# A change to a kernel

A Trainium2 kernel in raw Bass. Each change is traced through the code before it is run; then its result is given, and at the end why.

## The inputs

From the reference program:

~~~python
D_MODEL = 1024
BATCH = 1
SEQ = 128
DEPTH = 2
DEC_BATCH = 1
DEC_SEQ = 128
PAST_LEN = 128
GRID_W = 64
N_EVEN = (DEPTH + 1) // 2
N_ODD = DEPTH // 2
MLA_HEADS = 8
QK_NOPE = 64
QK_ROPE = 32
QK_HEAD = QK_NOPE + QK_ROPE
V_HEAD = 64
Q_LORA = 256
KV_LORA = 128
ROPE_THETA = 10000.0
MLA_WIDTH = MLA_HEADS * V_HEAD
SC_GROUPS = 8
SC_WIDTH = D_MODEL // 2
SC_KERNEL = 3
IN0_WIDTH = Q_LORA + KV_LORA + QK_ROPE + 3 * SC_WIDTH
IN0_SPLITS = (Q_LORA, Q_LORA + KV_LORA, Q_LORA + KV_LORA + QK_ROPE,
              Q_LORA + KV_LORA + QK_ROPE + SC_WIDTH, Q_LORA + KV_LORA + QK_ROPE + 2 * SC_WIDTH)
CONF_KERNEL = 31
D_FF = 2816
N_EXPERTS = 8
TOP_K = 2
D_FF_EXPERT = 3584
Q_BLOCK = 128
EPS = 1e-6
kernel_name = "hybrid_mla_shortconv_conformer_moe_dit_step"
~~~

The reference program's inputs, by name, type and shape:

~~~text
x_prompt: float32 [1, 128, 1024]
x_sample: float32 [1, 128, 1024]
cache_ckv: float32 [1, 1, 128, 128]
cache_kpe: float32 [1, 1, 128, 32]
c: float32 [1, 1024]
c_ctx: float32 [1024]
ada_w: float32 [2, 1024, 6144]
ada_b: float32 [2, 6144]
norm_mix: float32 [2, 1024]
norm_ffn: float32 [2, 1024]
w_in: float32 [1, 1024, 1952]
q_a_norm: float32 [1, 256]
w_qb: float32 [1, 256, 768]
kv_a_norm: float32 [1, 128]
w_kvb: float32 [1, 128, 1024]
q_norm: float32 [1, 96]
k_norm: float32 [1, 96]
w_sc: float32 [1, 3, 512]
w_o: float32 [1, 1024, 1024]
ffn_gu: float32 [1, 1024, 5632]
ffn_down: float32 [1, 2816, 1024]
conv_pw1: float32 [1, 1024, 2048]
conv_pw1_b: float32 [1, 2048]
conv_dw: float32 [1, 31, 1024]
conv_dw_b: float32 [1, 1024]
conv_ln_g: float32 [1, 1024]
conv_ln_b: float32 [1, 1024]
conv_pw2: float32 [1, 1024, 1024]
conv_pw2_b: float32 [1, 1024]
router: float32 [1, 1024, 8]
moe_gu: float32 [1, 8, 1024, 7168]
moe_down: float32 [1, 8, 3584, 1024]
~~~

## The kernel

This version passes the check below. Parts that the changes do not touch are left out, as marked.

~~~python
import concourse.bass as bass
from concourse import mybir
from contextlib import ExitStack
F32 = mybir.dt.float32
F32R = mybir.dt.float32r
I32 = mybir.dt.int32
ALU = mybir.AluOpType
ACT = mybir.ActivationFunctionType
AX = mybir.AxisListType.X
P = 128
D = 1024
KT = D // P
KH = KT // 2
TILES = 2
TOK = TILES * P
# ... lines 16 to 22 left out
D_FF, D_FFE, EXPERTS = 2816, 3584, 8
# ... lines 24 to 37 left out
C_ID, C_BEFORE, C_ONES, C_IOTA = 0, P, 2 * P, 3 * P
# ... lines 39 to 43 left out
C_END = C_ID32 + CG
# ... lines 45 to 55 left out
NORM_C, LAT_C, HEAD_C = 8, 10, 16
# ... lines 57 to 124 left out
def build(nc, t, outs):
    ctx = ExitStack()
    with ctx:
        def sb(name, shape, dt=F32, where=None):
            return (where or ctx).enter_context(nc.sbuf_tensor(name, shape, dt))
# ... lines 130 to 134 left out
        xT = sb("xT", [P, KT, TOK])
        hid = sb("hid", [P, KT, TOK])
        hidH = sb("hidH", [P, KT, TOK], F32R)
        hidL = sb("hidL", [P, KT, TOK], F32R)
        ph = ExitStack()
# ... lines 140 to 142 left out
        ph = ExitStack()
        vTpad = sb("vTpad", [P, SCC, TILES, P + 2], where=ph)
        ph.close()
        ph = ExitStack()
# ... lines 147 to 149 left out
        ph = ExitStack()
        gate = sb("gate", [P, TILES, D], where=ph)
        xrow = sb("xrow", [P, TILES, D], where=ph)
        tokH = sb("tokH", [P, TILES, D], F32R, where=ph)
        tokL = sb("tokL", [P, TILES, D], F32R, where=ph)
# ... lines 155 to 161 stand in the diff
        rt = sb("rt", [P, 16, TILES, EXPERTS], where=ph)
        ecol = sb("ecol", [P, 4], where=ph)
        gcol = sb("gcol", [P, 4], where=ph)
        flag = sb("flag", [1, 1], I32, where=ph)
        ph.close()
        ph = ExitStack()
# ... lines 168 to 180 left out
        ph = ExitStack()
        act = sb("act", [P, 2, UC, TOK], where=ph)
        ph.close()
        ph = ExitStack()
# ... lines 185 to 188 left out
        ph = ExitStack()
# ... lines 190 to 192 left out
        ph = ExitStack()
# ... lines 194 to 197 left out
        const = sb("const", [P, C_END])
        par = sb("par", [P, NPAR])
        cond = sb("cond", [P, KT, 32])
# ... lines 201 to 207 stand in the diff
        row_index = sb("row_index", [P, 2, TILES], I32)
        gate_d = nc.dram_tensor("gate_rows", (TILES, D), F32).ap()
        rows_d = nc.dram_tensor("expert_rows", (KEPT * P + 1, D), F32).ap()
        conv_d = nc.dram_tensor("conv_rows", (PE_TILES * GROUPS, CG, TILES * UROW), F32).ap()
        bank = ctx.enter_context(nc.psum_tensor("bank", [P, 8, 512], F32))
        ident = const[:, C_ID:C_ID + P]
        ones = const[:, C_ONES:C_ONES + P]
        hid4 = hid[:, :, :].rearrange("p k (t n) -> p k t n", t=TILES)
        xhat = hid[:, :, :].rearrange("p k n -> p (k n)").rearrange("p (t d) -> p t d", t=TILES)
# ... lines 217 to 228 left out
        router_w = pcol("router", (KT, EXPERTS))
        sems = {}
        def S(name):
            if name not in sems:
                sems[name] = ctx.enter_context(nc.semaphore(name))
            return sems[name]
        class Steps:
            def __init__(self, eng):
                self.eng, self.n = eng, {}
            def mark(self, ins, name):
                ins.then_inc(S(name), 1)
                self.n[name] = self.n.get(name, 0) + 1
                return self.n[name]
            def do(self, ins, name):
                self.eng.wait_ge(S(name), self.mark(ins, name))
        def cat(ap):
            return ap.rearrange("p a b -> p (a b)")
# ... lines 246 to 275 left out
            return m // 2, (m % 2) * TOK
        def conv_in(k):
# ... lines 278 to 283 stand in the diff
        @block.sync
        def _(sp):
# ... lines 286 to 326 left out
            for h in range(2):
                sp.dma_start(xT[:, h * KH:(h + 1) * KH, :], t["x"][:, h * KH:(h + 1) * KH, :]).then_inc(S(f"x_in{h}"), 16)
# ... lines 329 to 358 left out
            def write_out(passes):
                for i, (h, tt) in enumerate([(h, tt) for h in range(2) for tt in range(TILES)]):
                    cols = slice(h * 512, (h + 1) * 512)
                    sp.wait_ge(S("y_ready"), 4 * passes + i + 1)
                    sp.dma_start(outs[tt][0][:, cols], xrow[:, tt, cols]).then_inc(S("y_out"), 16)
# ... lines 364 to 383 left out
        def _(pool):
            st = Steps(pool)
            st.do(pool.memset(small[:, 0:8], -0.5), "exponent")
            def inverse_root(c0, cw):
                pool.wait_ge(S("ms_ready"), st.n.get("rstd_ready", 0) + 1)
# ... lines 389 to 427 left out
            st.do(pool.tensor_tensor(pw2_gb[:, :, :], mod[:, 1, 2], par[:, b0:b0 + KT].unsqueeze(2).to_broadcast(
                [P, KT, 2]), ALU.mult), "pw2_bias")
            inverse_root(NORM_C, 2)
            pool.wait_ge(S("ln_low"), KT)
            pool.wait_ge(S("residual"), 8)
            st.mark(pool.tensor_tensor(
                xT[:, :, :].rearrange("p k (t n) -> p (k t) n", t=TILES),
                xT[:, :, :].rearrange("p k (t n) -> p (k t) n", t=TILES),
                cat(pw2_gb[:, :, :]).unsqueeze(2).to_broadcast([P, KT * TILES, P]), ALU.add), "x_biased")
            inverse_root(NORM_C, 2)
            pool.wait_ge(S("gate_row"), 2)
            for half, p0 in enumerate((64, 96)):
                pool.dma_start(gate_d[:, half * 512:(half + 1) * 512], gate_b[p0:p0 + TILES, :]).then_inc(S("gate_kept"), 16)
# ... lines 441 to 448 stand in the diff
            for e in range(KEPT):
                pool.wait_ge(S("out_high"), 2 * e + 2)
# ... lines 451 to 464 left out
        def _(a):
            st = Steps(a)
            a.dma_start(par[:, :], t["params"]).then_inc(S("par_in"), 16)
            a.dma_start(const[:, :], t["table"]).then_inc(S("const_in"), 16)
            a.dma_start(zc[:, 2, :], t["cache_ckv"]).then_inc(S("cache_in"), 16)
            a.dma_start(kpe[:, 2, :], t["cache_kpe"]).then_inc(S("cache_in"), 16)
            def high_part(n, w=PIECE):
# ... lines 472 to 475 left out
                a.activation(high[:, n % SPLITS, 0:w], raw[:, m % RAWS, 0:w], ACT.Copy).then_inc(S("high_ready"), 1)
            def named(*piece):
                high_part(NUM[piece], width(piece))
            def square_pair(i, p):
                if i:
                    a.wait_ge(S("residual"), 4 * (i - 1) + p + 1)
                else:
                    a.wait_ge(S(f"x_in{p // 2}"), 16)
                st.mark(a.activation(hid[:, 2 * p:2 * p + 2, :], xT[:, 2 * p:2 * p + 2, :], ACT.Square), "sq")
            def modulate_latents(i, k):
                l, w = i // 2, i % 2
                a.wait_ge(S("t_ready"), 4 * i + k // 2 + 1)
                if i:
                    a.wait_ge(S("aff_ready"), i)
                else:
                    a.wait_ge(S("aff0_ready"), k // 2 + 1)
                st.mark(a.activation(hid4[:, k, 1, :], hid4[:, k, 1, :], ACT.Identity,
                                     bias=mod[:, l, 3 * w, k, 1:2], scale=aff[:, k, 1:2]), "hid_lat")
            def hidden_high(i, k):
                a.wait_ge(S("hid_ctx"), KT * i + k + 1)
                a.wait_ge(S("hid_lat"), KT * i + k + 1)
# ... lines 497 to 563 left out
            def head_transposes_out(i):
                dst = qT[:, i] if i < 2 else kT[:, i - 2]
                g = COLS["head_gain"][0] + (0, 1, 2, 3, 2)[i]
                for half in range(2):
                    a.wait_ge(S("heads_T"), 2 * i + half + 1)
# ... lines 569 to 681 left out
            for p in range(4):
                a.wait_ge(S("ln_scaled"), p + 1)
                for k in (2 * p, 2 * p + 1):
                    g, b = COLS["ln_g"][0] + k, COLS["ln_b"][0] + k
                    st.mark(a.activation(hid[:, k, :], hid[:, k, :], ACT.Silu, bias=par[:, b:b + 1],
                                         scale=par[:, g:g + 1]), "ln_silu")
                for k in (2 * p, 2 * p + 1):
                    a.wait_ge(S("ln_silu"), k + 1)
                    st.mark(a.activation(hidH[:, k, :], hid[:, k, :], ACT.Copy), "ln_high")
            named("pw2", 1, 0)
            named("pw2", 1, 1)
            def first_expert(kind, u):
                i = NUM_E[(kind, u)]
                n, m = N_DENSE + i, N_SPLIT + i
                a.wait_ge(S(f"raw_in{n % RAWS}"), expert_value(N_DENSE, i)[0])
# ... lines 697 to 721 stand in the diff
                            a.wait_ge(S("gathered"), 8 * q + 4 * part + g + 1)
                            a.activation(cat(dst[:, 2 * g:2 * g + 2, :]), bank[:, (6, 7, 0, 1)[g], :],
                                         ACT.Copy).then_inc(S("slot_ready"), 1)
                def gather_out(e):
                    for part, dst in enumerate((slotH, slotL)):
                        for kh in range(2):
                            i = 2 * part + kh
                            a.wait_ge(S("gathered"), e * 4 + (4 * ge + i + 1))
                            a.activation(dst[:, kh * KH:(kh + 1) * KH, :],
                                         bank[:, (6, 0)[part] + kh, :].rearrange("p (k n) -> p k n", k=KH),
                                         ACT.Copy).then_inc(S("slot_ready"), 1)
                def part(e, kind, u):
# ... lines 734 to 738 left out
                    a.activation(high[:, m % SPLITS, :], raw[:, n % RAWS, :], ACT.Copy).then_inc(S("high_ready"), 1)
# ... lines 740 to 742 left out
                def act_high(e, w):
                    a.wait_ge(S("e_T"), e * UNITS_E + (ge * UNITS_E + w + 1))
                    if w >= 2:
                        a.wait_ge(S("piece_used"), e * PER_E + (split + NUM_E[("d", w - 2)] + 1))
                    a.activation(upH[:, w % 2, :, 0:P], bank[:, 2 + w % 2, 0:UNIT].rearrange(
                        "p (c n) -> p c n", c=UC), ACT.Copy).then_inc(S("e_high"), 1)
                def parts(e, i0, i1, last=True):
                    for i in range(i0, i1):
                        if i < PER_E:
                            part(e, *STREAM_E[i])
                        elif not last:
                            part(e + 1, *STREAM_E[i - PER_E])
                def body(e, last):
                    for u in range(1, UNITS_E):
                        parts(e, ahead(u - 1), ahead(u), last)
                        silu(e, u)
                        act_high(e, u - 1)
                        if u == 5 and (last or passes):
# ... lines 761 to 770 stand in the diff
                        gather_out(e + 1)
                    if not last and not passes and e % 2:
                        pair_gather_out((e + 1) // 2)
                    parts(e, PER_E + 2, PER_E + LEAD - 1, last)
                    for h in range(2):
                        if h:
                            a.wait_ge(S("piece_used"), e * PER_E + (split + PER_E))
                        else:
                            a.wait_ge(S("half_down"), e + (ge + 1))
# ... lines 780 to 785 left out
                        a.activation(dst[:, h * 512:(h + 1) * 512], bank[:, 4 + h, :], ACT.Copy).then_inc(
                            S("out_high"), 1)
# ... lines 788 to 804 stand in the diff
                    st.mark(a.activation(small[:, 2:4], small[:, 0:2], ACT.Exp), "top2_exp")
                    parts(0, 4, LEAD - 1)
# ... lines 807 to 822 left out
        def _(v):
            st = Steps(v)
            def low_part(n, w=PIECE):
                v.wait_ge(S("high_ready"), n + 1)
                v.tensor_tensor(low[:, STREAM[SPLIT[n]] % RAWS, 0:w], raw[:, STREAM[SPLIT[n]] % RAWS, 0:w],
                                high[:, n % SPLITS, 0:w].bitcast(F32), ALU.subtract).then_inc(S("low_ready"), 1)
# ... lines 829 to 838 left out
            def scaled(i, p):
                v.wait_ge(S("bc_ready"), (1, 3, 4, 6)[i])
                st.mark(v.tensor_tensor(hid[:, 2 * p:2 * p + 2, :], xT[:, 2 * p:2 * p + 2, :],
                                        bank[:, 7, TOK:2 * TOK].unsqueeze(1).to_broadcast([P, 2, TOK]), ALU.mult),
                        "t_ready")
# ... lines 844 to 866 left out
            def modulate_context(i, k):
                l, w = i // 2, i % 2
                v.wait_ge(S("t_ready"), 4 * i + k // 2 + 1)
                st.mark(v.tensor_scalar(hid4[:, k, 0, :], hid4[:, k, 0, :], aff[:, k, 0:1], mod[:, l, 3 * w, k, 0:1],
                                        ALU.mult, ALU.add), "hid_ctx")
# ... lines 872 to 920 left out
            def residual(i, between={}):
                l, vec = ((0, 2), (0, 5), (1, 2))[i]
                for p in range(4):
                    if p == 3:
                        squares_added(i + 1, 1)
                        if i != 1:
                            squares_added(i + 1, 2)
                            squares_folded()
                    if p in between:
                        between[p]()
                    pair_done(i, p)
                    for m in (2 * p, 2 * p + 1):
                        b, c0 = pw2_bank(m) if i == 2 else wide_bank(m)
                        for tt in range(TILES):
                            xs = xT[:, m, tt * P:(tt + 1) * P]
                            last = m % 2 and tt == TILES - 1
                            st.mark(v.scalar_tensor_tensor(xs, bank[:, b, c0 + tt * P:c0 + (tt + 1) * P],
                                                           mod[:, l, vec, m, tt:tt + 1], xs, ALU.mult, ALU.add),
                                    "residual" if last else "res_part")
# ... lines 940 to 1025 left out
            def heads_norm(i):
                h = heads_raw[:, i % 2]
                v.wait_ge(S("rstd_ready"), 3 + i)
# ... lines 1029 to 1242 left out
            def first_expert(kind, u):
                i = NUM_E[(kind, u)]
                n, m = N_DENSE + i, N_SPLIT + i
                v.wait_ge(S("high_ready"), m + 1)
                v.tensor_tensor(low[:, n % RAWS, :], raw[:, n % RAWS, :],
# ... lines 1248 to 1292 stand in the diff
                st.do(v.tensor_scalar(rows, rows, -float(KEPT * P + 1), None, ALU.add), "route_part")
                st.do(v.tensor_scalar(kept, r(POS), float(P), None, ALU.is_le), "route_part")
                st.do(v.tensor_tensor(rows, rows, kept, ALU.mult), "route_part")
                st.do(v.memset(rows[:, :, KEPT:EXPERTS], 0.0), "route_part")
                for j, mask in enumerate((MASK1, MASK2)):
                    st.do(v.tensor_tensor(kept, rows, r(mask), ALU.mult), "route_part")
                    st.do(v.tensor_reduce(small[:, 8 + 2 * j:10 + 2 * j], kept, AX, ALU.add), "route_part")
                st.do(v.tensor_scalar(small[:, 8:12], small[:, 8:12], float(KEPT * P), None, ALU.add), "route_part")
                st.do(v.tensor_copy(row_index[:, :, :].rearrange("p j t -> p (j t)"), small[:, 8:12]), "index_ready")
                v.wait_ge(S("top2_exp"), 1)
                st.do(v.tensor_scalar(small[:, 4:6], small[:, 2:4], 1.0, None, ALU.add), "route_part")
                st.do(v.reciprocal(small[:, 4:6], small[:, 4:6]), "route_part")
                st.do(v.tensor_tensor(small[:, 6:8], small[:, 2:4], small[:, 4:6], ALU.mult), "route_part")
                st.do(v.tensor_tensor(r(MASK1), r(MASK1), wide(4), ALU.mult), "route_part")
                st.do(v.tensor_tensor(r(MASK2), r(MASK2), wide(6), ALU.mult), "route_part")
                st.do(v.tensor_tensor(r(G), r(MASK1), r(MASK2), ALU.add), "route_part")
                st.do(v.tensor_copy(route[:, 0:EXPERTS, 2:4].rearrange("p e t -> p t e"), r(G)), "route_part")
                st.do(v.tensor_copy(flag[0:1, 0:1], small[0:1, 14:15]), "flag_ready")
            def experts(first, split, passes):
                ge = passes * EXPERTS
                def pick_of(e):
                    def count(m):
                        return e * 3 + (3 * ge + m)
                    v.tensor_copy(ecol[:, 0:2], route[:, bass.ds(e, 1), 0:2].rearrange("p a b -> p (a b)")
                                  ).then_inc(S("ecol_ready"), 1)
                    v.wait_ge(S("ecol_ready"), count(1))
# ... lines 1319 to 1336 stand in the diff
                    i = NUM_E[(kind, u)]
                    n, m = first + i, split + i
                    v.wait_ge(S("high_ready"), e * PER_E + (m + 1))
                    v.tensor_tensor(low[:, n % RAWS, :], raw[:, n % RAWS, :],
                                    high[:, m % SPLITS, :].bitcast(F32), ALU.subtract).then_inc(S("low_ready"), 1)
                def up(e, u):
                    v.wait_ge(S("e_silu"), e * UNITS_E + (ge * UNITS_E + u + 1))
                    v.tensor_tensor(eact[:, u % 2, :], eact[:, u % 2, :], bank[:, u % 2, UNIT:2 * UNIT],
                                    ALU.mult).then_inc(S("e_act"), 1)
                def act_low(e, w):
                    v.wait_ge(S("e_high"), e * UNITS_E + (ge * UNITS_E + w + 1))
                    v.tensor_tensor(upL[:, w % 2, :, 0:P],
                                    bank[:, 2 + w % 2, 0:UNIT].rearrange("p (c n) -> p c n", c=UC),
                                    upH[:, w % 2, :, 0:P].bitcast(F32), ALU.subtract).then_inc(S("e_low"), 1)
                def parts(e, i0, i1, last=True):
                    for i in range(i0, i1):
                        if i < PER_E:
                            part(e, *STREAM_E[i])
                        elif not last:
                            part(e + 1, *STREAM_E[i - PER_E])
                def body(e, last):
                    for u in range(1, UNITS_E):
                        parts(e, ahead(u - 1), ahead(u), last)
                        up(e, u)
                        act_low(e, u - 1)
                        if u == 5 and not last and passes:
# ... lines 1363 to 1369 stand in the diff
                        if last and not passes and 3 <= u <= 6:
                            kept_experts(u - 3)
# ... lines 1372 to 1382 left out
                    for h in range(2):
                        v.wait_ge(S("out_high"), e * 2 + (2 * ge + h + 1))
                        v.tensor_tensor(outL[:, h * 512:(h + 1) * 512], bank[:, 4 + h, :],
                                        outH[:, h * 512:(h + 1) * 512].bitcast(F32), ALU.subtract).then_inc(
# ... lines 1387 to 1406 left out
                def kept_experts(step):
                    j, tt, add = step // 4, step // 2 % 2, step % 2
                    if step == 0:
                        v.wait_ge(S("gate_in"), 32)
                        v.wait_ge(S("x_row"), TILES)
# ... lines 1412 to 1419 left out
                def earlier_experts(step):
# ... lines 1421 to 1425 left out
                    else:
                        st.do(v.tensor_tensor(xrow[:, tt, :], xrow[:, tt, :], xhat[:, tt, :], ALU.add), "y_gated")
# ... lines 1428 to 1430 left out
                    parts(0, 0, LEAD)
                    up(0, 0)
# ... lines 1433 to 1439 stand in the diff
                    parts(0, LEAD - 1, LEAD)
                    gate_values()
# ... lines 1442 to 1453 left out
        def _(pe):
# ... lines 1455 to 1504 left out
            def tile_sums(src, b, c0, first, last):
                for tt in range(TILES):
                    ins = pe.matmul(bank[:, b, c0 + tt * P:c0 + (tt + 1) * P], src[:, tt * P:(tt + 1) * P], ones,
                                    start=first and tt == 0, stop=last and tt == 1)
                return ins
            def norm_sum(i, p):
# ... lines 1511 to 1517 left out
                for k in ((6, 7) if p == 3 else (0, 1) if p == 1 or i == 0 else (4, 5) if i == 2 else (0,)):
                    ins = tile_sums(hid[:, k, :], 7, 0, k == 0, k == KT - 1)
                if p == 3:
                    st.mark(ins, "norm_sum")
            def broadcast(b, c0, root, n, count):
                pe.wait_ge(S("rstd_ready"), count)
                for i in range(n):
                    last = pe.matmul(bank[:, b, c0 + i * P:c0 + (i + 1) * P],
                                     small[:, root + i:root + i + 1].to_broadcast([P, P]), ident, start=i == 0,
                                     stop=i == n - 1)
                st.mark(last, "bc_ready")
            def spare(b, c0, n):
                for _ in range(n):
                    pe.matmul(bank[:, b, c0:c0 + P], ident, const[:, 0:P], start=True, stop=True)
            def chunk(piece, kk0, out_of, rows, by_tile, after, starts, between={}):
# ... lines 1533 to 1539 left out
                for m, k in order:
                    kk = kk0 + k
# ... lines 1542 to 1554 left out
            def split_ready(i):
                def rows(kk):
                    pe.wait_ge(S("n_low"), KT * i + kk + 1)
# ... lines 1558 to 1627 left out
            def heads_transposed(i, halves=(0, 1)):
                pe.wait_ge(S("heads_normed"), i + 1)
                for half in halves:
                    if i or half:
                        pe.wait_ge(S("heads_out"), 2 * i + half)
# ... lines 1633 to 1725 left out
            def unit_product(piece, kk0, b0, rows):
# ... lines 1727 to 1730 left out
                for k in range(KH):
                    kk = kk0 + k
# ... lines 1733 to 1797 left out
            def ln_sums(ks, first, last):
                for k in ks:
                    ins = pe.matmul(bank[:, 7, 0:TOK], ones, hid[:, k, :], start=first and k == ks[0],
# ... lines 1801 to 1821 left out
            broadcast(5, 0, NORM_C, TILES, 10)
# ... lines 1823 to 1826 left out
            def ln_rows(kk):
                pe.wait_ge(S("ln_low"), kk + 1)
            chunk(("pw2", 0, 0), 0, pw2_out(0), ln_rows, False, {}, 0)
            for kk in range(KH, KT):
                ln_rows(kk)
            ada_sum(5)
# ... lines 1833 to 1861 stand in the diff
                for k in range(KT):
# ... lines 1863 to 1871 stand in the diff
            pe.matmul(bank[:, 6, EXPERTS:2 * EXPERTS], before, rt[:, M, 1], start=False, stop=True)
# ... lines 1873 to 1881 stand in the diff
                    pe.wait_ge(S("pickR_ready"), e + (ge + 1))
                    for part, src in enumerate((tokH, tokL)):
                        if part:
                            pe.wait_ge(S("tok_low"), TILES)
                        for kh in range(2):
                            for k in range(KH):
                                kk = kh * KH + k
                                for tt in range(TILES):
                                    last = pe.matmul(bank[:, (6, 0)[part] + kh, k * P:(k + 1) * P],
# ... lines 1891 to 1896 stand in the diff
                        if part:
                            pe.wait_ge(S("tok_low"), TILES)
                        for g in range(4):
                            if part:
                                pe.wait_ge(S("slot_ready"), 8 * q + g + 1)
                            elif g == 2:
                                pe.wait_ge(S("tok_low"), 1)
                            for k in range(2):
                                kk = 2 * g + k
                                for tt in range(TILES):
                                    last = pe.matmul(bank[:, (6, 7, 0, 1)[g], k * TOK:(k + 1) * TOK],
                                                     src[:, tt, kk * P:(kk + 1) * P], pickR[:, tt, :],
                                                     start=k == 0 and tt == 0, stop=k == 1 and tt == TILES - 1)
                            last.then_inc(S("gathered"), 1)
                def half(e):
# ... lines 1912 to 1923 stand in the diff
                        last.then_inc(S("piece_used"), 1)
                def gate_up_first(e):
                    if passes:
                        pe.wait_ge(S("slot_ready"), e * 4 + (4 * ge + 4))
                    else:
                        pe.wait_ge(S("slot_ready"), 8 * (e // 2) + 8)
                    gate_up(e, 0)
                def e_T(e, u):
                    pe.wait_ge(S("e_act"), e * UNITS_E + (ge * UNITS_E + u + 1))
                    if u >= 2:
                        pe.wait_ge(S("e_low"), e * UNITS_E + (ge * UNITS_E + u - 1))
# ... lines 1935 to 1938 left out
                def e_down(e, u):
                    m = split + NUM_E[("d", u)]
                    ready(e, m)
                    pe.wait_ge(S("e_low"), e * UNITS_E + (ge * UNITS_E + u + 1))
# ... lines 1943 to 1952 left out
                def body(e, last_expert):
                    for u in range(1, UNITS_E):
                        gate_up(e, u)
# ... lines 1956 to 1959 left out
                            pe.wait_ge(S("out_high"), 2 * e)
                        if u >= 2:
# ... lines 1962 to 1968 stand in the diff
                        pe.wait_ge(S("back_ready"), e + 2)
                        gather(e + 1)
                    if not last_expert and not passes and e % 2:
                        pair_gather((e + 1) // 2)
                    e_down(e, UNITS_E - 2)
                    e_down(e, UNITS_E - 1)
                    if not last_expert:
                        gate_up_first(e + 1)
# ... lines 1977 to 1986 left out
                                      start=False, stop=True).then_inc(S("scattered"), 1)
                if passes:
# ... lines 1989 to 1997 stand in the diff
                else:
                    for e in range(EXPERTS - 1):
# ... lines 2000 to 2026 left out
        for tt in range(TILES):
# ... lines 2028 to 2105 left out
~~~

## The check

Each version is built for the chip and then run in the instruction-level simulator with its race detector on. The run must end, and the outputs must be finite and agree with the reference within bounds. A version can fail by a data race, a semaphore race, a deadlock, NaN or inf, wrong values, a read of memory that it has not written, or a refusal by the build. The simulator fills memory that was never written with NaN and refuses most reads of bytes that still belong to an earlier tile. The race detector takes semaphore waits and drains, with what follows from them, as order. Queue order serves between TensorE's matmuls and transposes, except in the row-tile case below; on another engine it does not order a compute instruction's write after an earlier compute instruction's read, whatever the distance. It also counts as data races, when nothing orders them, two engines on one PSUM bank and 32-partition quadrant, reads included; two matmuls from different row tiles of one tiling mode into one bank and quadrant; and two Pool instructions in which different Q7 cores both read or both write the same 16 partitions, the cores being counted from each operand's start partition. A wait on an engine's compute instruction covers its earlier compute instructions. Most reads of SBUF or PSUM bytes last written under another tensor's name are refused, padding included.

## Change 1, to the kernel above

~~~diff
--- before.py
+++ after.py
@@ -155,7 +155,12 @@
         outH = sb("outH", [P, D], F32R, where=ph)
         outL = sb("outL", [P, D], F32R, where=ph)
         eact = sb("eact", [P, 2, UNIT], where=ph)
-        pick = sb("pick", [P, TILES, 2 * P], where=ph)
+        wr = sb("wr", [P, KT, TILES, EXPERTS], where=ph)
+        above = sb("above", [P, TILES, EXPERTS, EXPERTS], where=ph)
+        level = sb("level", [P, TILES, EXPERTS, EXPERTS], where=ph)
+        lower = sb("lower", [P, EXPERTS, EXPERTS], where=ph)
+        shift_w = sb("shift_w", [P, TILES * EXPERTS], where=ph)
+        shift_lg = sb("shift_lg", [P, TILES, EXPERTS], where=ph)
         pickR = sb("pickR", [P, TILES, 2 * P], F32R, where=ph)
         backR = sb("backR", [P, TILES, P], F32R, where=ph)
         route = sb("route", [P, EXPERTS, 4], where=ph)
@@ -201,7 +206,6 @@
         mod = sb("mod", [P, 2, 6, KT, 2])
         aff = sb("aff", [P, KT, 2])
         gate_b = sb("gate_b", [P, 512])
-        lgT = sb("lgT", [EXPERTS, TOK])
         pw2_gb = sb("pw2_gb", [P, KT, 2])
         ada4 = sb("ada4", [P, 512])
         small = sb("small", [P, 160])
@@ -278,6 +282,9 @@
             return uV[:, k] if k < DVE_TILES else uP[:, k - DVE_TILES]
         def conv_tiles(u):
             return max(UC * u, DVE_TILES) - DVE_TILES, UC * (u + 1) - DVE_TILES
+        first_gather = [(part, g) for g in range(4) for part in range(2)]
+        def first_gather_bank(part, g):
+            return g if part else 6 + g % 2
         def kept_rows(e):
             return kept[:, e % 2, :]
         block = ctx.enter_context(nc.Block())
@@ -441,8 +448,7 @@
             pool.wait_ge(S("gate_kept"), 32)
             for tt in range(TILES):
                 pool.dma_start(gate[:, tt, :], gate_d[tt:tt + 1, :].partition_broadcast(P)).then_inc(S("gate_in"), 16)
-            pool.wait_ge(S("tok_T"), TILES)
-            pool.wait_ge(S("logits"), 1)
+            pool.wait_ge(S("tok_T"), 4)
             st.mark(pool.memset(xhat[:, :, :], 0.0), "y_part")
             pool.wait_ge(S("y_part"), 1)
             pool.dma_start(rows_d[KEPT * P:KEPT * P + 1, :], xhat[0:1, 0, :]).then_inc(S("zero_row"), 16)
@@ -697,25 +703,33 @@
                 a.wait_ge(S("piece_used"), m - SPLITS + 1)
                 a.activation(high[:, m % SPLITS, :], raw[:, n % RAWS, :], ACT.Copy).then_inc(S("high_ready"), 1)
             first_expert("a", 0)
+            square_pair(3, 0)
+            square_pair(3, 1)
+            first_expert("b", 0)
+            square_pair(3, 2)
+            square_pair(3, 3)
+            def row_out(tt):
+                a.wait_ge(S("x_T"), tt + 1)
+                st.mark(a.activation(xrow[:, tt, :], cat(bank[:, 4:6, :]), ACT.Copy), "x_row")
+            def token_high(p):
+                a.wait_ge(S("tok_T"), p + 1)
+                st.mark(a.activation(tokH[:, :, 2 * p * P:2 * (p + 1) * P],
+                                     bank[:, p, :].rearrange("p (t n) -> p t n", t=TILES), ACT.Copy), "tok_high")
+            first_expert("a", 1)
+            row_out(0)
             for p in range(4):
-                square_pair(3, p)
-            first_expert("b", 0)
-            for k in range(KT):
-                modulate_latents(3, k)
-            first_expert("a", 1)
-            a.wait_ge(S("logits_T"), 1)
-            st.mark(a.activation(lgT[:, :], bank[0:EXPERTS, 6, 0:TOK], ACT.Copy), "logits_out")
-            for tt in range(TILES):
-                a.wait_ge(S("tok_T"), tt + 1)
-                st.mark(a.activation(tokH[:, tt, :], cat(bank[:, 2 * tt:2 * tt + 2, :]), ACT.Copy), "tok_high")
+                modulate_latents(3, 2 * p)
+                modulate_latents(3, 2 * p + 1)
+                if p:
+                    token_high(p - 1)
+            token_high(3)
             def experts(first, split, passes):
                 ge = passes * EXPERTS
-                def picked(e):
-                    a.wait_ge(S("pick_ready"), e + (ge + 1))
-                    a.activation(pickR[:, :, 0:P], pick[:, :, 0:P], ACT.Copy).then_inc(S("pickR_ready"), 1)
-                def pair_picked(q):
-                    a.wait_ge(S("pick_ready"), 2 * q + 2)
-                    a.activation(pickR[:, :, :], pick[:, :, :], ACT.Copy).then_inc(S("pickR_ready"), 2)
+                def first_gather_out():
+                    for i, (part, g) in enumerate(first_gather):
+                        a.wait_ge(S("gathered"), i + 1)
+                        a.activation(cat((hidH, hidL)[part][:, 2 * g:2 * g + 2, :]),
+                                     bank[:, first_gather_bank(part, g), :], ACT.Copy).then_inc(S("slot_ready"), 1)
                 def pair_gather_out(q):
                     for part, dst in enumerate((hidH, hidL)):
                         for g in range(4):
@@ -761,10 +775,6 @@
                             a.wait_ge(S("back_T"), e + 2 if passes else 1)
                             a.activation(cat(backR[:, :, :]), bank[:, 6, 0:TILES * P], ACT.Copy).then_inc(
                                 S("back_ready"), 1)
-                        if u == 7 and not last and passes:
-                            picked(e + 1)
-                        if u == 7 and not last and not passes and e % 2:
-                            pair_picked((e + 1) // 2)
                     parts(e, ahead(UNITS_E - 1), PER_E + 2, last)
                     act_high(e, UNITS_E - 1)
                     if not last and passes:
@@ -788,17 +798,11 @@
                     if not last:
                         parts(e, PER_E + LEAD - 1, PER_E + LEAD, last)
                         silu(e + 1, 0)
-                def row_out(tt):
-                    a.wait_ge(S("x_T"), tt + 1)
-                    st.mark(a.activation(xrow[:, tt, :], cat(bank[:, 4:6, :]), ACT.Copy), "x_row")
                 if passes:
                     parts(0, 0, LEAD)
-                    picked(0)
                     gather_out(0)
                 else:
-                    pair_picked(0)
-                    row_out(0)
-                    pair_gather_out(0)
+                    first_gather_out()
                     parts(0, 3, 4)
                     row_out(1)
                     a.wait_ge(S("top2_diff"), 1)
@@ -1248,45 +1252,77 @@
                                 high[:, m % SPLITS, :].bitcast(F32), ALU.subtract).then_inc(S("low_ready"), 1)
             first_expert("a", 0)
             gain_scale(3)
+            st.mark(v.tensor_tensor(wr[:, :, :, :], router_w.unsqueeze(2).to_broadcast([P, KT, TILES, EXPERTS]),
+                                    aff[:, :, :].unsqueeze(3).to_broadcast([P, KT, TILES, EXPERTS]), ALU.mult),
+                    "router_ready")
+            st.do(v.tensor_tensor(above[:, :, :, :],
+                                  mod[:, 1, 3].rearrange("p k t -> p t k").unsqueeze(2).to_broadcast(
+                                      [P, TILES, EXPERTS, KT]),
+                                  router_w.rearrange("p k e -> p e k").unsqueeze(1).to_broadcast(
+                                      [P, TILES, EXPERTS, KT]), ALU.mult), "route_part")
+            st.mark(v.tensor_reduce(shift_w[:, :].rearrange("p (t e) -> p t e", t=TILES), above[:, :, :, :], AX, ALU.add),
+                    "router_ready")
+            iota_e = const[:, C_IOTA:C_IOTA + EXPERTS]
+            st.do(v.tensor_tensor(lower[:, :, :], iota_e.unsqueeze(1).to_broadcast([P, EXPERTS, EXPERTS]),
+                                  iota_e.unsqueeze(2).to_broadcast([P, EXPERTS, EXPERTS]), ALU.is_lt), "route_part")
             v.wait_ge(S("x_biased"), 1)
-            residual(2)
+            def shift_read():
+                v.wait_ge(S("shift_T"), 1)
+                st.do(v.tensor_copy(shift_lg[:, :, :], bank[:, 4, 0:TILES * EXPERTS].rearrange(
+                    "p (t e) -> p t e", t=TILES)), "shift_read")
+            residual(2, {2: lambda: first_expert("b", 0), 3: shift_read})
             norm_sums_read(3)
-            for p in range(4):
+            def hidden_pair(p):
                 scaled(3, p)
                 for k in (2 * p, 2 * p + 1):
                     modulate_context(3, k)
-            first_expert("b", 0)
-            LG, M1, EQ, MASK1, LG2, MASK2, G, M, BACK, POS = range(10)
+            LG, CNT, MASK1, LG2, MASK2, G, M, POS = range(8)
             r = lambda i: rt[:, i]
             iota8 = const[:, C_IOTA:C_IOTA + EXPERTS].unsqueeze(1).to_broadcast([P, TILES, EXPERTS])
             def wide(c0):
                 return small[:, c0:c0 + TILES].unsqueeze(2).to_broadcast([P, TILES, EXPERTS])
-            logits = bank[:, 7, 0:TILES * EXPERTS].rearrange("p (t e) -> p t e", t=TILES)
-            iota_back = r(BACK)[:, 0].unsqueeze(1).to_broadcast([P, TILES, EXPERTS])
-            st.do(v.tensor_scalar(r(BACK)[:, 0], const[:, C_IOTA:C_IOTA + EXPERTS], -float(EXPERTS), None, ALU.add),
+            partial = bank[:, 6, 0:TILES * EXPERTS].rearrange("p (t e) -> p t e", t=TILES)
+            v.wait_ge(S("logits"), 1)
+            v.wait_ge(S("rstd_ready"), 11)
+            for tt in range(TILES):
+                st.mark(v.scalar_tensor_tensor(r(LG)[:, tt], partial[:, tt], small[:, NORM_C + tt:NORM_C + tt + 1],
+                                               shift_lg[:, tt], ALU.mult, ALU.add), "route_part")
+            v.wait_ge(S("route_part"), st.n["route_part"])
+            other = r(LG).unsqueeze(2).to_broadcast([P, TILES, EXPERTS, EXPERTS])
+            own = r(LG).unsqueeze(3).to_broadcast([P, TILES, EXPERTS, EXPERTS])
+            st.mark(v.tensor_tensor(level[:, :, :, :], other, own, ALU.is_ge), "route_part")
+            st.mark(v.tensor_tensor(above[:, :, :, :], other, own, ALU.is_gt), "route_part")
+            v.wait_ge(S("route_part"), st.n["route_part"])
+            st.do(v.tensor_tensor(level[:, :, :, :], level[:, :, :, :],
+                                  lower[:, :, :].unsqueeze(1).to_broadcast([P, TILES, EXPERTS, EXPERTS]), ALU.mult),
                   "route_part")
-            def first_of_max(src, c_max, c_idx, out):
-                st.do(v.tensor_reduce(small[:, c_max:c_max + TILES], src, AX, ALU.max), "route_part")
-                st.do(v.tensor_tensor(r(EQ), src, wide(c_max), ALU.is_equal), "route_part")
-                st.do(v.scalar_tensor_tensor(r(EQ), r(EQ), -float(EXPERTS), iota8, ALU.mult, ALU.add), "route_part")
-                st.do(v.tensor_reduce(small[:, c_idx:c_idx + TILES], r(EQ), AX, ALU.min), "route_part")
-                st.do(v.tensor_tensor(r(out), iota_back, wide(c_idx), ALU.is_equal), "route_part")
-            def token_low(tt):
-                v.wait_ge(S("tok_high"), tt + 1)
-                st.mark(v.tensor_tensor(tokL[:, tt, :], cat(bank[:, 2 * tt:2 * tt + 2, :]),
-                                        tokH[:, tt, :].bitcast(F32), ALU.subtract), "tok_low")
-            v.wait_ge(S("logits"), 1)
-            first_of_max(logits, 8, 12, MASK1)
-            st.do(v.scalar_tensor_tensor(r(LG2), r(MASK1), -3.0e38, logits, ALU.mult, ALU.add), "route_part")
-            first_of_max(r(LG2), 10, 12, MASK2)
-            st.do(v.tensor_tensor(r(M), r(MASK1), r(MASK2), ALU.add), "chosen")
-            st.do(v.tensor_tensor(small[:, 0:2], small[:, 10:12], small[:, 8:10], ALU.subtract), "top2_diff")
-            token_low(0)
+            st.mark(v.tensor_tensor(above[:, :, :, :], above[:, :, :, :], level[:, :, :, :], ALU.max), "route_part")
+            scaled(3, 0)
+            v.wait_ge(S("route_part"), st.n["route_part"])
+            st.mark(v.tensor_reduce(r(CNT), above[:, :, :, :], AX, ALU.add), "route_part")
+            modulate_context(3, 0)
+            v.wait_ge(S("route_part"), st.n["route_part"])
+            st.mark(v.tensor_scalar(r(M), r(CNT), 2.0, None, ALU.is_lt), "chosen")
+            modulate_context(3, 1)
+            v.wait_ge(S("chosen"), 1)
+            hidden_pair(1)
+            def token_low(p):
+                v.wait_ge(S("tok_high"), p + 1)
+                st.mark(v.tensor_tensor(tokL[:, :, 2 * p * P:2 * (p + 1) * P],
+                                        bank[:, p, :].rearrange("p (t n) -> p t n", t=TILES),
+                                        tokH[:, :, 2 * p * P:2 * (p + 1) * P].bitcast(F32), ALU.subtract), "tok_low")
             v.wait_ge(S("slots"), 1)
             pos = bank[:, 6, 0:TILES * EXPERTS].rearrange("p (t e) -> p t e", t=TILES)
             st.do(v.scalar_tensor_tensor(r(POS), pos, 1.0, r(M), ALU.add, ALU.mult), "route_part")
             st.do(v.tensor_scalar(route[:, 0:EXPERTS, 0:2].rearrange("p e t -> p t e"), r(POS), -1.0, None, ALU.add),
                   "route_part")
+            def top2_values():
+                st.mark(v.tensor_scalar(r(MASK1), r(CNT), 0.0, None, ALU.is_equal), "route_part")
+                st.mark(v.tensor_scalar(r(MASK2), r(CNT), 1.0, None, ALU.is_equal), "route_part")
+                st.do(v.tensor_reduce(small[:, 8:10], r(LG), AX, ALU.max), "route_part")
+                st.do(v.tensor_tensor(r(LG2), r(LG), r(MASK2), ALU.mult), "route_part")
+                st.do(v.tensor_reduce(small[:, 10:12], r(LG2), AX, ALU.add), "route_part")
+                st.do(v.tensor_tensor(small[:, 0:2], small[:, 10:12], small[:, 8:10], ALU.subtract), "top2_diff")
             def gate_values():
                 rows, kept = rt[:, 10], rt[:, 11]
                 st.do(v.scalar_tensor_tensor(rows, iota8, float(P), r(POS), ALU.mult, ALU.add), "route_part")
@@ -1319,18 +1355,18 @@
                     v.tensor_scalar(ecol[:, 0:2], ecol[:, 0:2], -float(passes * P), None, ALU.add).then_inc(
                         S("ecol_ready"), 1)
                     v.wait_ge(S("ecol_ready"), count(2))
-                    v.tensor_scalar(pick[:, 0, 0:P], const[:, C_IOTA:C_IOTA + P], ecol[:, 0:1], None,
+                    v.tensor_scalar(pickR[:, 0, 0:P], const[:, C_IOTA:C_IOTA + P], ecol[:, 0:1], None,
                                     ALU.is_equal).then_inc(S("ecol_ready"), 1)
-                    v.tensor_scalar(pick[:, 1, 0:P], const[:, C_IOTA:C_IOTA + P], ecol[:, 1:2], None,
-                                    ALU.is_equal).then_inc(S("pick_ready"), 1)
-                    v.wait_ge(S("pick_ready"), e + (ge + 1))
+                    v.tensor_scalar(pickR[:, 1, 0:P], const[:, C_IOTA:C_IOTA + P], ecol[:, 1:2], None,
+                                    ALU.is_equal).then_inc(S("pickR_ready"), 1)
+                    v.wait_ge(S("pickR_ready"), e + (ge + 1))
                 def pick_pair(q):
                     for w in range(2):
                         for tt in range(TILES):
-                            ins = v.tensor_scalar(pick[:, tt, w * P:(w + 1) * P], const[:, C_IOTA:C_IOTA + P],
+                            ins = v.tensor_scalar(pickR[:, tt, w * P:(w + 1) * P], const[:, C_IOTA:C_IOTA + P],
                                                   route[:, 2 * q + w, tt:tt + 1], None, ALU.is_equal)
                             if w and tt:
-                                ins.then_inc(S("pick_ready"), 2)
+                                ins.then_inc(S("pickR_ready"), 2)
                             else:
                                 ins.then_inc(S("ecol_ready"), 2)
                 def part(e, kind, u):
@@ -1363,7 +1399,7 @@
                             v.wait_ge(S("back_T"), e + 2)
                             pick_of(e + 1)
                         if u == 5 and not last and not passes and e % 2:
-                            v.wait_ge(S("pickR_ready"), e + 1)
+                            v.wait_ge(S("gathered"), 4 * (e + 1))
                             pick_pair((e + 1) // 2)
                         if last and passes and 7 <= u <= 10:
                             earlier_experts(u - 7)
@@ -1433,7 +1469,13 @@
                 else:
                     pick_pair(0)
                     st.do(v.tensor_reduce(small[:, 14:15], bank[:, 6, 16:16 + EXPERTS], AX, ALU.max), "slots_read")
+                    token_low(0)
+                    hidden_pair(2)
                     token_low(1)
+                    hidden_pair(3)
+                    token_low(2)
+                    token_low(3)
+                    top2_values()
                     first_expert("a", 1)
                     parts(0, 3, LEAD - 1)
                     up(0, 0)
@@ -1833,29 +1875,22 @@
             chunk(("pw2", 0, 1), 4, pw2_out(0), None, True, {(1, KH - 1): "out_pair"}, 0)
             chunk(("pw2", 1, 0), 0, pw2_out(1), None, False, {}, 0)
             chunk(("pw2", 1, 1), 4, pw2_out(1), None, True, {(1, KH - 1): "out_pair"}, 0)
+            pe.wait_ge(S("router_ready"), 2)
+            st.mark(pe.matmul(bank[:, 4, 0:TILES * EXPERTS], ones, shift_w[:, :], start=True, stop=True), "shift_T")
+            def logits_pair(p):
+                pe.wait_ge(S("residual"), 8 + p + 1)
+                for k in (2 * p, 2 * p + 1):
+                    for tt in range(TILES):
+                        last = pe.matmul(bank[:, 6, tt * EXPERTS:(tt + 1) * EXPERTS], xT[:, k, tt * P:(tt + 1) * P],
+                                         wr[:, k, tt, :], start=k == 0 and tt == 0, stop=k == KT - 1 and tt == TILES - 1)
+                if p == 3:
+                    st.mark(last, "logits")
+            logits_pair(0)
+            logits_pair(1)
             norm_sum(3, 2)
-            spare(4, 0, 4)
+            logits_pair(2)
             norm_sum(3, 3)
-            spare(4, 0, 4)
-            broadcast(7, TOK, NORM_C, TILES, 11)
-            spare(4, 0, 6)
-            for k in range(KT):
-                pe.wait_ge(S("hid_ctx"), 3 * KT + k + 1)
-                pe.wait_ge(S("hid_lat"), 3 * KT + k + 1)
-                last = pe.matmul(bank[0:EXPERTS, 6, 0:TOK], router_w[:, k, :], hid[:, k, :], start=k == 0,
-                                 stop=k == KT - 1)
-            st.mark(last, "logits_T")
-            spare(4, 0, 4)
-            pe.wait_ge(S("logits_out"), 1)
-            for tt in range(TILES):
-                last = pe.transpose(bank[:, 7, tt * EXPERTS:(tt + 1) * EXPERTS], lgT[:, tt * P:(tt + 1) * P],
-                                    ident[0:EXPERTS, 0:EXPERTS])
-            st.mark(last, "logits")
-            for tt in range(TILES):
-                for k in range(KT):
-                    last = pe.transpose(bank[:, 2 * tt + k // 4, (k % 4) * P:(k % 4 + 1) * P],
-                                        hid[:, k, tt * P:(tt + 1) * P], ident)
-                st.mark(last, "tok_T")
+            logits_pair(3)
             def x_transposed(tt):
                 if tt:
                     pe.wait_ge(S("x_row"), tt)
@@ -1863,9 +1898,22 @@
                     last = pe.transpose(bank[:, 4 + k // 4, (k % 4) * P:(k % 4 + 1) * P],
                                         xT[:, k, tt * P:(tt + 1) * P], ident)
                 st.mark(last, "x_T")
-            spare(5, 0, 3)
+            def tokens_transposed(p):
+                for k in (2 * p, 2 * p + 1):
+                    pe.wait_ge(S("hid_ctx"), 3 * KT + k + 1)
+                    pe.wait_ge(S("hid_lat"), 3 * KT + k + 1)
+                for tt in range(TILES):
+                    for k in range(2):
+                        last = pe.transpose(bank[:, p, (2 * tt + k) * P:(2 * tt + k + 1) * P],
+                                            hid[:, 2 * p + k, tt * P:(tt + 1) * P], ident)
+                st.mark(last, "tok_T")
+            pe.wait_ge(S("shift_read"), 1)
+            x_transposed(0)
+            broadcast(7, TOK, NORM_C, TILES, 11)
+            spare(7, 0, 6)
+            tokens_transposed(0)
             pe.wait_ge(S("chosen"), 1)
-            M = 7
+            M = 6
             before = const[:, C_BEFORE:C_BEFORE + P]
             pe.matmul(bank[:, 6, 0:EXPERTS], before, rt[:, M, 0], start=True, stop=True)
             pe.matmul(bank[:, 6, EXPERTS:2 * EXPERTS], ones, rt[:, M, 0], start=True, stop=False)
@@ -1873,9 +1921,8 @@
             pe.matmul(bank[:, 6, 2 * EXPERTS:3 * EXPERTS], ones, rt[:, M, 0], start=True, stop=False)
             st.mark(pe.matmul(bank[:, 6, 2 * EXPERTS:3 * EXPERTS], ones, rt[:, M, 1], start=False, stop=True),
                     "slots")
-            x_transposed(0)
-            spare(7, 2 * P, 3)
-            pe.wait_ge(S("slots_read"), 1)
+            for p in range(1, 4):
+                tokens_transposed(p)
             def experts(first, split, passes):
                 ge = passes * EXPERTS
                 def gather(e):
@@ -1891,6 +1938,26 @@
                                                      src[:, tt, kk * P:(kk + 1) * P], pickR[:, tt, 0:P],
                                                      start=tt == 0, stop=tt == TILES - 1)
                             last.then_inc(S("gathered"), 1)
+                def first_pair_gather():
+                    pe.wait_ge(S("pickR_ready"), 2)
+                    pe.wait_ge(S("slots_read"), 1)
+                    pe.wait_ge(S("t_ready"), 16)
+                    for part, g in first_gather:
+                        if part:
+                            pe.wait_ge(S("tok_low"), g + 1)
+                        else:
+                            pe.wait_ge(S("tok_high"), g + 1)
+                            if g >= 2:
+                                pe.wait_ge(S("slot_ready"), 2 * (g - 2) + 1)
+                        if (part, g) == (0, 3):
+                            x_transposed(1)
+                        for k in range(2):
+                            kk = 2 * g + k
+                            for tt in range(TILES):
+                                last = pe.matmul(bank[:, first_gather_bank(part, g), k * TOK:(k + 1) * TOK],
+                                                 (tokH, tokL)[part][:, tt, kk * P:(kk + 1) * P], pickR[:, tt, :],
+                                                 start=k == 0 and tt == 0, stop=k == 1 and tt == TILES - 1)
+                        last.then_inc(S("gathered"), 1)
                 def pair_gather(q):
                     pe.wait_ge(S("pickR_ready"), 2 * q + 2)
                     for part, src in enumerate((tokH, tokL)):
@@ -1912,12 +1979,14 @@
                     return 0 if passes else (e % 2) * P
                 def ready(e, m):
                     pe.wait_ge(S("low_ready"), e * PER_E + (m + 1))
-                def gate_up(e, u):
+                def gate_up(e, u, slots=False):
                     for kh, kind in enumerate("ab"):
                         m = split + NUM_E[(kind, u)]
                         ready(e, m)
                         for k in range(KH):
                             kk = kh * KH + k
+                            if slots and k % 2 == 0:
+                                pe.wait_ge(S("slot_ready"), kk + 2)
                             last = mm3(bank[:, u % 2, :], hidH[:, kk, half(e):half(e) + P], hidL[:, kk, half(e):half(e) + P],
                                        w_slot(high, m % SPLITS, (KH, 512))[:, k, :],
                                        w_slot(low, low_slot(m), (KH, 512))[:, k, :], kk == 0, kk == KT - 1)
@@ -1962,7 +2031,7 @@
                             e_down(e, u - 2)
                         if u == 3 and (last_expert or passes):
                             for tt in range(TILES):
-                                last = pe.transpose(bank[:, 6, tt * P:(tt + 1) * P], pick[:, tt, half(e):half(e) + P], ident)
+                                last = pe.transpose(bank[:, 6, tt * P:(tt + 1) * P], pickR[:, tt, half(e):half(e) + P].bitcast(F32), ident)
                             last.then_inc(S("back_T"), 1)
                     e_T(e, UNITS_E - 1)
                     if not last_expert and passes:
@@ -1989,9 +2058,11 @@
                     pe.wait_ge(S("y_part"), 5)
                     gather(0)
                 else:
-                    pair_gather(0)
-                    x_transposed(1)
-                gate_up_first(0)
+                    first_pair_gather()
+                if passes:
+                    gate_up_first(0)
+                else:
+                    gate_up(0, 0, True)
                 if passes:
                     with pe.Fori(0, EXPERTS - 1) as e:
                         body(e, False)
~~~

### Trace

1. The hunks in order.
 - Allocation: `pick` goes; `wr`, `above`, `level`, `lower`, `shift_w`, `shift_lg` come; `lgT` goes.
 - Helpers: `first_gather`, `first_gather_bank` (banks 0-3 and 6/7).
 - Pool: the `xhat` memset waits for `tok_T` 4; its `logits` wait goes.
 - ScalarE: squares interleaved with expert pieces, `row_out(0)` earlier, `token_high(p)` on banks 0-3, `first_gather_out`; `picked` and `pair_picked` go.
 - VectorE: router weights and shift, `shift_read` of bank 4, logits from bank 6, rank counting in `above`/`level`, hidden pairs interleaved, `token_low(p)`, `top2_values`, picks written straight to `pickR`.
 - TensorE: `shift_T` in bank 4, `logits_pair` in bank 6, `x_transposed(0)` in banks 4/5, `broadcast(7, TOK, ...)` then `spare(7, 0, 6)`, `tokens_transposed`, `first_pair_gather`, `gate_up(..., slots=True)`, and the back transpose from `pickR`.

2. Space: `pick` was 2 * 256 * 4 = 2048 bytes. The new tensors are 512 + 512 + 512 + 256 + 64 + 64 = 1920 bytes, and `lgT` (1024 bytes) also leaves. The phase shrinks, so space cannot be the fault.

3. Is the new ranking right? `lower[e, e']` compares e' (from `unsqueeze(1)`) with e by `is_lt`, so it is 1 where e' < e. `level` holds LG[e'] >= LG[e], multiplied by `lower`; `above` holds LG[e'] > LG[e]; their max summed over e' is the number of experts ahead of e. Counts 0 and 1 are top 1 and top 2, and `M` is count < 2. Ties go to the lower index. The shapes need KT = EXPERTS = 8 for `above` as the shift product, which holds. The logit rstd * (x · w * aff) + mod · w equals the modulated product that it replaces.

4. Are the reuses of `above` ordered? Its first reader is the reduce marked `router_ready`, with no wait by VectorE itself. The following `lower` instruction is an `st.do`, so its wait covers that reduce. The `is_gt` write comes later and is clear. The read of `aff` just after `gain_scale(3)` depends on that function's body, which is left out; nothing is concluded from it.

5. Can the moved pieces deadlock? In `residual(2)`, `between[2]` runs VectorE's `first_expert("b", 0)`, needing ScalarE's high part. ScalarE runs `square_pair(3, 0)` and `(3, 1)` first, needing `residual` 9 and 10; both are marked in p = 0 and 1. `shift_read` at p = 3 needs `shift_T`, which needs `router_ready` 2, marked before the residual, and the pw2 chunks. No cycle shows.

6. Bank 4: `shift_T` writes it, `shift_read` copies it out, and TensorE executes `pe.wait_ge(S("shift_read"), 1)` before `x_transposed(0)`. That line closes it. Bank 6: `logits_pair(0)` to `(3)` write with one start and one stop, VectorE reads after `logits` 1, and the slot matmuls follow `chosen` 1, which VectorE marks after the LG reads were waited for. Closed.

7. Bank 7. TensorE's stream is:
 `broadcast(7, TOK, NORM_C, TILES, 11)`
 `spare(7, 0, 6)`
 `tokens_transposed(0)`.
 The broadcast writes columns 256 to 511 of bank 7 on 128 partitions; its second and last matmul carries `st.mark(last, "bc_ready")`, taking the count to 6. The spare then issues six matmuls into `bank[:, 7, 0:128]` on all four quadrants. `spare` contains only the matmul, with no wait.
 VectorE's `scaled(3, p)` is `v.wait_ge(S("bc_ready"), (1, 3, 4, 6)[i])`, then a tensor_tensor reading `bank[:, 7, TOK:2 * TOK]`. With i = 3 it is released at 6, at the last broadcast matmul, before any of the six spares is covered.
 Does some other line order them?

8. VectorE to TensorE first: the only waits between the mark and the spares would have to name `t_ready` or something after it. There is none; `hid_ctx` is waited for inside `tokens_transposed`, after the spares, and `t_ready` 16 only in `first_pair_gather`. TensorE to VectorE next: before `scaled(3, 0)` VectorE has waited for `logits`, `rstd_ready` 11, its own `route_part` and `bc_ready` 6. The first and last are TensorE marks and both precede the spares in issue order. So spares 1 to 6 and `scaled(3, 0)` are unordered in both directions. `hidden_pair(1)` needs only `chosen`, marked by VectorE, so it adds no order either.

9. Disjoint columns do not help: the Trainium skill's PSUM page states that TensorE writes against VectorE reads in one bank and quadrant collide even at different addresses, with wrong data for the reader. The check counts exactly that as a data race. The old version put these fillers at `spare(4, 0, 6)`, away from bank 7, and its `spare(7, 2 * P, 3)` came after the `hid_ctx` waits that covered all the scaling.

10. The rest of the gather, checked briefly. Part 1 of group g writes bank g after `tok_low` g + 1, which follows `tok_high` g + 1, so both readers are done. Bank 6 waits for `slots_read`, bank 7 for `t_ready` 16, and the second use of 6 or 7 for `slot_ready` 1 or 3; in `first_gather` order these are the copies of (0, 0) and (0, 1). `x_transposed(1)` waits for `x_row` 1, so banks 4 and 5 are read. `gate_up` with `slots` waits for `slot_ready` kk + 2 at even kk, 2, 4, 6, 8, matching two copies per group.

11. Remaining items: `pickR` for pair 1 is rewritten after `gathered` 4 * (e + 1) = 8 at e = 1, all eight first products. The memset of `xhat` after `tok_T` 4 covers TensorE's reads of `hid`, because the last of them carries the fourth mark. `top2_values` overwrites `small[:, 8:10]`, the rstd columns, after `bc_ready` 6 and the waited LG reads, so no reader is lost.

12. Forecast: the unordered bank 7 pair, six spare matmuls against `scaled(3, 0)`, is present on every schedule, as no semaphore joins the two. No earlier fault was found in the printed lines. A data race is expected.

Verdict before the run: it fails with a data race (chance of passing: 6 in 100).

### Result

The version failed with a data race.

~~~text
PsumBankConflict: PSUM bank conflict (core 0): DVE READ(bank) and the earlier PE WRITE(bank) both use PSUM bank 7, partitions 0-31, and nothing orders them: the earlier instruction is PE instruction #3406 and engine DVE is only synchronized with PE instructions through #3400.
Prior Instruction I-10708 :  PE Matmult out=[dt.float32@bank_set+3584:[[4096, 128], [1, 128]]] in=[dt.float32@const_set:[[618, 128], [1, 128]], dt.float32@const_set:[[618, 128], [1, 128]]] start_tensor_calc=True stop_tensor_calc=True tile_size=(128, 128) tile_position=(0, 0) 
Current Instruction I-5224 : DVE TensorTensor wait:S[bc_ready]>=6 out=[dt.float32@hid_set:[[2048, 128], [1, 512]]] in=[dt.float32@xT_set:[[2048, 128], [1, 512]], dt.float32@bank_set+3840:[[4096, 128], [0, 2], [1, 256]]] op=AluOpType.mult  update:S[t_ready]++1
~~~

## Trying a fix

Steps 7 to 9 found it. PE #3406 is the last of six matmuls of `spare(7, 0, 6)`; DVE, released by `bc_ready` 6, is synchronized only through #3400. The fillers need a bank without readers, followed by a TensorE rewrite: bank 0, next written by `tokens_transposed(0)`, fits; bank 4 now holds the x transpose.

~~~diff
--- before.py
+++ after.py
@@ -1911,5 +1911,5 @@
             x_transposed(0)
             broadcast(7, TOK, NORM_C, TILES, 11)
-            spare(7, 0, 6)
+            spare(0, 0, 6)
             tokens_transposed(0)
             pe.wait_ge(S("chosen"), 1)
~~~

After the patch, only the broadcast precedes the bank 7 scaling reads, and `bc_ready` 6 covers it. Bank 0 likely held pw2 output; `logits_pair(3)` has already waited for `residual` 12, after all residual reads. The transposes overwrite the filler in TensorE queue order before `tok_T` 1 releases a reader. Counts and space are unchanged. The risks are the bank map in left-out lines and a second fault behind this one; both look small. Chance of passing: 80 in 100.

The patched version passed the check.

The pass confirms that moving the six fillers to bank 0 removes the reported conflict and uncovers no second one; the patched version was not run on a chip. It cures the fault and gives up no overlap or part of the change. "Only the broadcast precedes the bank 7 scaling reads" is false: the norm sums write bank 7 earlier, which `bc_ready` 6 also covers. Bank 0's pw2 use was a guess at left-out lines.

## Why change 1 failed

The deciding rule goes by bank and 32-partition quadrant, whatever the columns: the Trainium skill's PSUM page states it, and the message reports bank 7, partitions 0-31, for two accesses whose columns differ. Before the change, the fillers issued during the scaling were kept in bank 4.

A run on a chip could go wrong: the PSUM page reports error status 1004 and mostly wrong data for the colliding reader. Whether the accesses overlap in time was not run.

The trace in hindsight. The forecast was right. Steps 7 and 8 decided it.

Step 8 has one false phrase, "`hidden_pair(1)` needs only `chosen`". Its `scaled(3, 1)` also waits for `bc_ready` 6, and `modulate_context(3, 2)` for `t_ready` 4 * 3 + 1 + 1 = 14. Neither orders the spares, so the finding stands.

Recounted and right: 1920 against 2048 bytes, `gathered` 8, `slot_ready` 1 and 3.

Step 4 left `gain_scale(3)` open because its body is left out. The patched version's pass settles that, the ranking, and the gather order for the check only.

To carry over. When filler matmuls move to another PSUM bank, check that every read or write of that bank and quadrant by another engine is ordered before or after them, whatever the columns. An increment on one matmul does not cover the matmuls issued after it.
